# A change to a kernel

A Trainium2 kernel in raw Bass. Each change is traced through the code before it is run; then its result is given, and at the end why.

## The inputs

From the reference program:

~~~python
D_MODEL = 2048
BATCH = 1
SEQ = 256
DEPTH = 2
N_META = 16
HEAD_DIM = 64
SSM_WIDTH = D_MODEL // 2
SSM_GROUP = 16
SSM_GROUPS = SSM_WIDTH // SSM_GROUP
SSM_STATE = 64
FOX_WIDTH = D_MODEL // 4
FOX_HEADS = FOX_WIDTH // HEAD_DIM
DSA_WIDTH = D_MODEL - SSM_WIDTH - FOX_WIDTH
DSA_HEADS = DSA_WIDTH // HEAD_DIM
KV_RANK = D_MODEL // 16
IDX_HEADS = 16
IDX_DIM = 64
TOPK_MAX = 256
ROPE_THETA = 500000.0
ROT_DIM = HEAD_DIM // 4
D_FF = 11 * D_MODEL // 4
CONV_WIDTH = 3
Q_BLOCK = 128
LN_EPS = 1e-5
RMS_EPS = 1e-6
NEG_INF = -1e30
DT_MIN = 0.001
DT_MAX = 0.1
ALPHA = (2.0 * DEPTH) ** 0.25
BETA = (8.0 * DEPTH) ** -0.25
IN_SPLITS = (SSM_WIDTH, FOX_WIDTH, FOX_WIDTH, FOX_WIDTH, FOX_HEADS, DSA_WIDTH, KV_RANK,
             IDX_HEADS * IDX_DIM, IDX_DIM, IDX_HEADS)
IN_WIDTH = sum(IN_SPLITS)
SPLIT_POINTS = tuple(int(s) for s in np.cumsum(IN_SPLITS)[:-1])
GROUP_SPLIT_POINTS = (SSM_WIDTH, SSM_WIDTH + FOX_WIDTH)
kernel_name = 'hybrid_s5_fox_dsa_trunk'
~~~

The reference program's inputs, by name, type and shape:

~~~text
x: float32 [1, 256, 2048]
meta_tokens: float32 [16, 2048]
ln_in_g: float32 [2048]
ln_in_b: float32 [2048]
w_in: float32 [2, 2048, 4312]
ssm_lam_re: float32 [2, 64, 64]
ssm_lam_im: float32 [2, 64, 64]
ssm_log_dt: float32 [2, 64]
ssm_b_re: float32 [2, 64, 64, 16]
ssm_b_im: float32 [2, 64, 64, 16]
ssm_c_re: float32 [2, 64, 16, 64]
ssm_c_im: float32 [2, 64, 16, 64]
ssm_d: float32 [2, 1024]
ssm_glu_w: float32 [2, 1024, 1024]
ssm_glu_b: float32 [2, 1024]
fox_f_bias: float32 [2, 8]
kv_norm_g: float32 [2, 128]
w_kv_up: float32 [2, 128, 1024]
mix_norm_g: float32 [2, 2048]
w_out: float32 [2, 2048, 2048]
ln1_g: float32 [2, 2048]
ln1_b: float32 [2, 2048]
w_up: float32 [2, 2048, 11264]
conv_w: float32 [2, 3, 11264]
conv_b: float32 [2, 11264]
w_down: float32 [2, 5632, 2048]
ln2_g: float32 [2, 2048]
ln2_b: float32 [2, 2048]
~~~

## The kernel

This version passes the check below. Parts that the changes do not touch are left out, as marked.

~~~python
from contextlib import ExitStack
import concourse.bass as bass
import numpy as np
from concourse import mybir
F32 = mybir.dt.float32
F32R = mybir.dt.float32r
ALU = mybir.AluOpType
ACT = mybir.ActivationFunctionType
AX_X = mybir.AxisListType.X
P = 128
D_MODEL, SEQ, N_META, DEPTH = 2048, 256, 16, 2
NT = SEQ + N_META
HEAD = 64
SSM_W, GROUP, STATE = D_MODEL // 2, 16, 64
HEADS = 8
KV_RANK = 128
IDX_HEADS = 16
TOPK = min(256, SEQ // 4)
D_FF = 11 * D_MODEL // 4
ALPHA = (2.0 * DEPTH) ** 0.25
LN_EPS, RMS_EPS = 1e-5, 1e-6
NEG = -1e30
HALF_PI = 1.5707963
TAKEN = -3e38
SCALE = HEAD ** -0.5
TWO_PI_LOW = 6.283185
ROUND = 12582912.0
DT = D_MODEL // P
FT = D_FF // P
UT = SSM_W // P
ST = SSM_W // GROUP * STATE // P
MASK_T = 96
QT = [(s, min(MASK_T, NT - s)) for s in range(0, NT, MASK_T)]
NQ = len(QT)
KB = 4
SLOTS = 4
PHASES = {"in": (18, DT // KB, 1), "glu": (4, UT // KB, 4), "out": (8, DT // KB, 2),
          "up": (FT, DT // KB, 2), "down": (8, FT // KB, 4)}
SPLIT = ("in", "out", "up", "down")
BLOCKS_PER_LAYER = sum(g * b for g, b, _ in PHASES.values())
GROUPS_PER_LAYER = sum(g for g, _, _ in PHASES.values())
SPLIT_PER_LAYER = sum(PHASES[p][0] * PHASES[p][1] for p in SPLIT)
def first_block(layer, phase):
    names = list(PHASES)
    return layer * BLOCKS_PER_LAYER + sum(PHASES[n][0] * PHASES[n][1] for n in names[:names.index(phase)])
def first_group(layer, phase):
    names = list(PHASES)
    return layer * GROUPS_PER_LAYER + sum(PHASES[n][0] for n in names[:names.index(phase)])
def first_split(layer, phase):
    return layer * SPLIT_PER_LAYER + sum(PHASES[n][0] * PHASES[n][1] for n in SPLIT[:SPLIT.index(phase)])
def first_low(layer, phase):
    mine = ("in",) if phase == "in" else ("out", "up", "down")
    size = {p: PHASES[p][0] * PHASES[p][1] for p in mine}
    return layer * sum(size.values()) + sum(size[p] for p in mine[:mine.index(phase)])
U0, IQ0, CKV, FFIW, IK, PADT, DQ0, FK0, FV0, FQ0 = 0, 8, 16, 17, 18, 19, 20, 24, 28, 32
PAIRS = ST // 2
GROUPS_IN = PHASES["in"][0]
STEPS = GROUPS_IN
ROPE_STEPS = {4: (0, 1), 5: (2, 3), 6: (4, 5), 7: (6, 7), 9: (8,), 10: (9, 10), 11: (11, 12), 16: (13, 14), 17: (15, 16)}
ROPES = 17
MS_STEP = 8
KV_STEPS = {12: (0, 1), 13: (2, 3), 14: (4, 5), 15: (6, 7)}
GATE_STEP = 10
IN_BLOCKS = PHASES["in"][0] * PHASES["in"][1]
CHUNKS = DT // 2
LAST_T0 = (N_META - 2, N_META)
UNITS = 2 * HEADS * NQ
V_BANKS = (4, 5, 7, 0, 1, 3)
GATE_NORM = 3
FOX_NORM = UNITS // 2 + 2
CONST = {}
# ... lines 72 to 76 left out
CONST_COLS = _at
PARAM = {}
# ... lines 79 to 86 left out
PARAM_COLS = _at
def hybrid_trunk(nc, x, stream, consts, params, ssm_b, ssm_c, w_kv, out):
    with ExitStack() as ctx:
        def sem(name):
            return ctx.enter_context(nc.semaphore(name))
        base = (nc.sbuf_base + 63) // 64 * 64
        cursor = {"at": base}
        def place(name, shape, dt=F32, at=None):
            size = 4 * int(np.prod(shape[1:]))
            where = cursor["at"] if at is None else at
            t = nc.alloc_sbuf_tensor_at(name, shape, dt, offset=where)
            if at is None:
                cursor["at"] += (size + 31) // 32 * 32
            return t, where + (size + 31) // 32 * 32
        h, _ = place("h", [P, DT, NT])
        x_lo, _ = place("x_lo", [P, DT, NT], F32R, at=base)
        raw_at = cursor["at"]
        raw, _ = place("raw", [P, SLOTS, KB, 2 * P])
        in_lo, _ = place("in_lo", [P, SLOTS, KB, 2 * P], F32R, at=raw_at)
        w_hi, _ = place("w_hi", [P, SLOTS, KB, 2 * P], F32R)
        par, _ = place("par", [P, PARAM_COLS])
        ones, _ = place("ones_p", [P, P])
        rstd, _ = place("rstd", [P, NT])
        low = cursor["at"]
        x_hi, e = place("x_hi", [P, DT, NT], F32R, at=low)
        high = e
        g_hi, e = place("g_hi", [P, FT, NT], F32R, at=high)
        g_lo, ffn_end = place("g_lo", [P, FT, NT], F32R, at=e)
        squares, _ = place("squares", [P, DT, NT], at=high)
        conv, e = place("conv", [P, 2, 2, NT], at=ffn_end)
        gate, e = place("gate", [P, 2, NT], at=e)
        prod, e = place("prod", [P, 2, NT], at=e)
        cpar, e = place("cpar", [P, 2, 8], at=e)
        w_lo, e = place("w_lo", [P, SLOTS, KB, 2 * P], F32R, at=e)
        w_lo_end = e
        hsum, _ = place("hsum", [P, 2, NT], at=ffn_end)
        assert e <= nc.sbuf_usable_end, (e, nc.sbuf_usable_end)
        end = nc.sbuf_usable_end
        proj, e = place("proj", [P, 36, NT], at=high)
        kv, e = place("kv", [P, 8, NT], at=e)
        y_lo = [place("gated_lo", [P, UT, NT], F32R, at=high)[0], place("attended_lo", [P, UT, NT], F32R, at=e)[0]]
        yssm, e = place("yssm", [P, UT, NT], at=e)
# ... lines 129 to 132 left out
        causal_r, e = place("causal_r", [P, MASK_T], F32R, at=e)
        sel_r, e = place("sel_r", [P, 2 * HEADS], F32R, at=e)
        mixer_end = e
        v_tok, e = place("v_tok", [P, 2, NQ, 512], at=mixer_end)
        y_tok, e = place("y_tok", [P, 2, NQ, 512], at=e)
        gate_sq, _ = place("gate_sq", [P, UT, NT], at=e - UT * NT * 4)
        work, e2 = place("work", [P, 2, NQ, NT], at=e)
# ... lines 140 to 147 left out
        y_at = (end - DT * NT * 4) // 32 * 32
        assert e <= y_at and w_lo_end <= y_at
        y_hi, e = place("y_hi", [P, DT, NT], F32R, at=y_at)
        table, e = place("table", [P, 2, 4, 2, NT], at=mixer_end)
        turns, e = place("turns", [P, 2, 2, NT], at=e)
        states, e = place("states", [P, 2, 2, 2, NT], at=e)
        side, e = place("side", [P, 2, NT], at=e)
        rot, e = place("rot", [P, 4, 2, 2, NT], at=e)
        b_st, e = place("b_st", [P, 2, UT, P], at=e)
        c_st, e = place("c_st", [P, 2, ST, 32], at=e)
        fgate, e = place("fgate", [8, 2, NT], at=e)
        cum, e = place("cum", [P, NT], F32R, at=e)
        assert y_at + UT * NT * 4 <= e - NT * 4 and e <= end, (e, end)
        ps = ctx.enter_context(nc.psum_tensor("ps", [P, 8, 512], F32))
        def const(name, rows=P, cols=None):
            at, n = CONST[name]
            return cst[0:rows, at:at + (cols or n)]
        def rope_tile(r):
            if r < 9:
                return proj[:, IQ0 + r if r < 8 else IK, :]
            return proj[:, DQ0 + r - 9, :] if r < 13 else kv[:, r - 13, :]
        def w_low(phase, slot):
            return (in_lo if phase == "in" else w_lo)[:, slot, :, :]
        def param(name, at, n=1, rows=P):
            o = PARAM[name][0] + at
            return par[0:rows, o:o + n]
# ... lines 174 to 177 left out
        x_loaded, par_loaded, mix_loaded, ones_made = sem("x_loaded"), sem("par_loaded"), sem("mix_loaded"), sem("ones_made")
        mean_made, centered, squared, var_made, dev_made = (sem(n) for n in (
            "mean_made", "centered", "squared", "var_made", "dev_made"))
        h_summed, sq_summed, scaled = sem("h_summed"), sem("sq_summed"), sem("scaled")
        h_made, xhi_made, xlo_made = sem("h_made"), sem("xhi_made"), sem("xlo_made")
        dt_made, freq_made, trig_made, c_made = (sem(n) for n in ("dt_made", "freq_made", "trig_made", "c_made"))
        turns_made, table_made, bu_made, bu_read, s_made, s_used, abs_made, y_read = (sem(n) for n in (
# ... lines 185 to 225 left out
            def low_part(l, n, loop=0):
                b = first_block(l, "in") + n
                slot = b % SLOTS
                pool.wait_ge(hi_made, loop + (first_split(l, "in") + n + 1))
                nc.gpsimd.tensor_tensor(w_low("in", slot), raw[:, slot, :, :], w_hi[:, slot, :, :].bitcast(F32),
                                        ALU.subtract).then_inc(in_lo_made, 1)
# ... lines 232 to 245 left out
        def _(pe):
            def products(l, phase, rhs, ready, t0=0):
                groups, blocks, body = PHASES[phase]
                b0, g0 = first_block(l, phase), first_group(l, phase)
                s0 = first_low(l, phase)
                with pe.Fori(0, groups // body) as it:
                    for g in range(body):
                        pe.wait_ge(psum_free, it * body + g0 + g + 1)
                        for b in range(blocks):
                            n = g * blocks + b
                            slot = (b0 + n) % SLOTS
                            pe.wait_ge(lo_made, it * (body * blocks) + (s0 + n + 1))
                            split_block(phase, slot, b, 2 * (g % 2), blocks * KB, rhs, ready if g == 0 else None, t0)
            def split_block(phase, slot, b, bank, tiles, rhs, ready=None, t0=0):
                lo_w = w_low(phase, slot)
                for kk in range(KB):
                    k = b * KB + kk
                    if ready and k % 2 == 0:
                        pe.wait_ge(*ready(k))
                    hi, lo = (part[:, t0:NT] for part in rhs(k))
                    for j in range(2):
                        acc = ps[:, bank + j, t0:NT]
                        cols = slice(j * P, j * P + P)
                        pe.matmul(acc, lo_w[:, kk, cols], hi, start=k == 0, stop=False)
                        pe.matmul(acc, w_hi[:, slot, kk, cols], lo, start=False, stop=False)
                        mm = pe.matmul(acc, w_hi[:, slot, kk, cols], hi, start=False, stop=k == tiles - 1)
                mm.then_inc(block_used, 1)
            def x_parts(k):
                return x_hi[:, k, :], x_lo[:, k, :]
            def layer_norm_sums(n):
                tiles = [hsum[:, k, :] for k in range(2)] if n else [h[:, k, :] for k in range(DT)]
                if n:
                    pe.wait_ge(h_summed, 8 * (n + 1))
                for k, tile in enumerate(tiles):
                    mm = pe.matmul(ps[:, 4, 0:NT], ones[:, :], tile, start=k == 0, stop=k == len(tiles) - 1)
                mm.then_inc(mean_made, 1)
                pe.wait_ge(sq_summed, n + 1)
                for k in range(2):
                    mm = pe.matmul(ps[:, 5, 0:NT], ones[:, :], squares[:, k, :], start=k == 0, stop=k == 1)
                mm.then_inc(var_made, 1)
            def state_inputs(l, pr):
                for e in range(2):
                    t = 2 * pr + e
                    rows = slice(32 * (t % 4), 32 * (t % 4) + 32)
                    for c in range(2):
                        mm = pe.matmul(ps[:, 4 + 2 * e + c, 0:NT], b_st[rows, c, t // 4, :],
                                       proj[rows, U0 + t // 4, :], start=True, stop=True)
                mm.then_inc(bu_made, 1)
            def state_outputs(l, pr):
                m = pr // 2
                if pr % 2 == 0 and l * UT + m:
                    pe.wait_ge(y_read, l * UT + m)
                pe.wait_ge(s_made, l * PAIRS + pr + 1)
                for e in range(2):
# ... lines 300 to 305 left out
            def in_blocks(l, g, blocks):
                if blocks[0] == 0:
                    pe.wait_ge(psum_free, first_group(l, "in") + g + 2)
                for b in blocks:
                    pe.wait_ge(in_lo_made, first_low(l, "in") + 4 * g + b + 1)
                    split_block("in", (first_block(l, "in") + 4 * g + b) % SLOTS, b, 0, DT, x_parts,
                                (lambda k: (xlo_made, CHUNKS * 2 * l + k // 2 + 1)) if g == 0 else None)
# ... lines 313 to 354 left out
            def prob_transposes(l, n):
                q = n % NQ
                qs, qn = QT[q]
                pe.wait_ge(prob_made, l * 48 + n + 1)
                if n >= 1:
                    pe.wait_ge(pt_made, l * 48 + n)
                for c in range(q + 1):
                    ks, kn = QT[c]
                    at = (q - c) * MASK_T
                    mm = pe.transpose(ps[0:kn, 6, at:at + qn], probs[0:qn, n % 2, ks:ks + kn], const("ident", qn, qn))
                mm.then_inc(ptr_made, 1)
# ... lines 366 to 376 left out
            def transpose_values(l):
                for n in range(2 * NQ):
                    ks, kn = QT[n % NQ]
                    for t in range(4):
                        src = proj[:, FV0 + t, ks:ks + kn] if n < NQ else kv[:, 4 + t, ks:ks + kn]
                        mm = pe.transpose(ps[0:kn, V_BANKS[n], t * P:t * P + P], src, const("ident"))
                    mm.then_inc(vt_made, 1)
            def index_scores(l, n):
                j, q = n // NQ, n % NQ
                qs, qn = QT[q]
                b = slice(64 * (j % 2), 64 * (j % 2) + 64)
                if n >= 4:
                    pe.wait_ge(idx_relu, l * 48 + n - 3)
                pe.matmul(ps[0:qn, 4 + n % 4, 0:qs + qn], proj[b, IQ0 + j // 2, qs:qs + qn],
                          proj[b, IK, 0:qs + qn], start=True, stop=True).then_inc(idx_mm, 1)
            def gate_group(l, g):
                pe.wait_ge(psum_free, first_group(l, "glu") + g + 1)
                for b in range(2):
                    n = 2 * g + b
                    pe.wait_ge(w_loaded[n % SLOTS], ((first_block(l, "glu") + n) // SLOTS + 1) * 16)
                    for kk in range(KB):
                        for j in range(2):
                            k = b * KB + kk
                            mm = pe.matmul(ps[:, 2 * (g % 2) + j, 0:NT], raw[:, n % SLOTS, kk, j * P:j * P + P],
                                           yssm[:, k, :], start=k == 0, stop=k == 7)
                    mm.then_inc(block_used, 1)
            def output_transposes(l, kind, q):
                n = kind * NQ + q
                qs, qn = QT[q]
                pe.wait_ge(ynorm, 6 * l + n + 1)
                if n >= 2:
                    pe.wait_ge(yt_made, 6 * l + n - 1)
                for t in range(4):
                    mm = pe.transpose(ps[:, 1 + 3 * kind + n % 2, t * MASK_T:t * MASK_T + qn],
                                      y_tok[0:qn, kind, q, t * P:t * P + P], const("ident", qn, qn))
                mm.then_inc(yt_mm, 1)
            pe.wait_ge(ones_made, 1)
            pe.wait_ge(x_loaded, 16)
            layer_norm_sums(0)
            for l in range(DEPTH):
                ln = 2 * l + 1
                in_blocks(l, 0, range(4))
# ... lines 419 to 476 left out
                products(l, "down", lambda k: (g_hi[:, k, :], g_lo[:, k, :]), lambda k: (g_made, FT * l + k + 2),
                         LAST_T0[1] if l == DEPTH - 1 else 0)
                pe.wait_ge(psum_free, first_group(l, "down") + 8 + 2)
                layer_norm_sums(ln + 1)
        @block.scalar
        def _(act):
            def cast(l, phase, n, loop=0):
                b = first_block(l, phase) + n
                slot = b % SLOTS
                act.wait_ge(w_loaded[slot], loop * (16 // SLOTS) + (b // SLOTS + 1) * 16)
                if b >= SLOTS:
                    act.wait_ge(block_used, loop + (b - SLOTS + 1))
                act.activation(w_hi[:, slot, :, :], raw[:, slot, :, :], ACT.Copy).then_inc(hi_made, 1)
            def layer_norm(n, gain, shift):
                for c in range(4):
                    act.wait_ge(centered, 4 * n + c + 1)
                    act.activation(squares[:, 4 * c:4 * c + 4, :], h[:, 4 * c:4 * c + 4, :], ACT.Square).then_inc(squared, 1)
                act.wait_ge(var_made, n + 1)
                act.activation(rstd[:, :], ps[:, 5, 0:NT], ACT.Sqrt, bias=LN_EPS, scale=1.0 / D_MODEL).then_inc(dev_made, 1)
                for c in range(CHUNKS):
                    act.wait_ge(scaled, CHUNKS * n + c + 1)
                    for k in range(2 * c, 2 * c + 2):
                        last = act.activation(h[:, k, :], h[:, k, :], ACT.Identity, bias=param(shift[0], shift[1] + k),
                                              scale=param(gain[0], gain[1] + k))
                    last.then_inc(h_made, 1)
                    if n < 2 * DEPTH:
                        act.wait_ge(h_made, CHUNKS * n + c + 1)
                        act.activation(x_hi[:, 2 * c:2 * c + 2, :], h[:, 2 * c:2 * c + 2, :], ACT.Copy).then_inc(xhi_made, 1)
            act.wait_ge(x_loaded, 16)
            for n in range(SLOTS):
                cast(0, "in", n)
            act.wait_ge(par_loaded, 16)
            layer_norm(0, ("ln_in_g", 0), ("ln_in_b", 0))
            for l in range(DEPTH):
                ln = 2 * l + 1
                act.activation(small[:, 0, :], param("log_dt", l * ST, ST), ACT.Exp).then_inc(dt_made, 1)
                cast(l, "in", 4)
                act.wait_ge(freq_made, l + 1)
                act.activation(small[:, 4, :], small[:, 1, :], ACT.Exp).then_inc(trig_made, 1)
                act.activation(small[:, 5, :], small[:, 3, :], ACT.Sin, scale=TWO_PI_LOW).then_inc(trig_made, 1)
                act.activation(small[:, 6, :], small[:, 7, :], ACT.Sin, bias=HALF_PI, scale=-TWO_PI_LOW).then_inc(trig_made, 1)
                def read_group(g):
                    act.wait_ge(block_used, first_block(l, "in") + 4 * (g + 1))
                    act.activation(proj[:, 2 * g:2 * g + 2, :], ps[:, 0:2, 0:NT], ACT.Copy).then_inc(psum_free, 1)
# ... lines 521 to 567 left out
                def gate_out(g):
                    if g < 4:
                        act.wait_ge(block_used, first_block(l, "glu") + 2 * (g + 1))
                        for j in range(2):
                            sg = act.activation(proj[:, 2 * g + j, :], ps[:, 2 * (g % 2) + j, 0:NT], ACT.Sigmoid,
                                                bias=param("glu_b", l * UT + 2 * g + j))
                        sg.then_inc(psum_free, 1)
                    if g:
                        act.wait_ge(glu_made, 4 * l + g)
                        act.activation(gate_sq[:, 2 * g - 2:2 * g, :], proj[:, 2 * g - 2:2 * g, :], ACT.Square).then_inc(glu_sq, 1)
# ... lines 578 to 587 left out
                def output_squares(kind, q):
                    n = 6 * l + NQ * kind + q
                    qn = QT[q][1]
                    act.wait_ge(o_read, l * UNITS + (kind + 1) * UNITS // 2)
                    if n:
                        act.wait_ge(ysq, n)
                    act.activation(relu[0:qn, 0:2, 0:256], y_tok[0:qn, kind, q, :].rearrange("p (a b) -> p a b", a=2), ACT.Square,
                                   accum_out=stat[0:qn, 3, NQ * kind + q:NQ * kind + q + 1]).then_inc(ysq, 1)
                def output_deviations(kind):
                    act.wait_ge(ysq, 6 * l + NQ * (kind + 1))
                    for q in range(NQ):
                        n = NQ * kind + q
                        qn = QT[q][1]
                        act.activation(stat[0:qn, 4, n:n + 1], stat[0:qn, 3, n:n + 1], ACT.Sqrt, bias=RMS_EPS,
                                       scale=1.0 / 512).then_inc(ysd, 1)
                def high_part(c):
                    if c < 2:
                        act.wait_ge(ymul, 2 * l + c + 1)
                    else:
                        act.wait_ge(yt_made, 6 * l + NQ * (c - 1))
                    src = proj[:, 4 * c:4 * c + 4, :] if c < 2 else yssm[:, 4 * c - 8:4 * c - 4, :]
                    act.activation(y_hi[:, 4 * c:4 * c + 4, :], src, ACT.Copy).then_inc(yhi_made, 1)
# ... lines 610 to 642 left out
                high_part(3)
                for n in range(SLOTS, PHASES["out"][0] * PHASES["out"][1]):
                    cast(l, "out", n)
                for n in range(4):
                    cast(l, "up", n)
                layer_norm(ln, ("ln1_g", l * DT), ("ln1_b", l * DT))
                def convolve(g, odd, i=0):
                    n = FT * l + g
                    conv_at = PARAM["conv"][0] + n * 8
                    if isinstance(i, int):
                        src = par_t(conv_at + 8 * i)
                    else:
                        src = par[:, bass.ds(i * 8 + conv_at, 8)]
                    act.activation(cpar[:, odd, :], src, ACT.Copy).then_inc(cpar_made, 1)
                    act.wait_ge(cpar_made, i + n + 1)
                    act.wait_ge(block_used, i * 4 + (first_block(l, "up") + 4 * (g + 1)))
                    for j in range(2):
                        act.activation(conv[:, odd, j, :], ps[:, 2 * odd + j, 0:NT], ACT.Identity,
                                       bias=cpar[:, odd, j:j + 1], scale=cpar[:, odd, 2 + j:3 + j]).then_inc(conv_a, 1)
                    act.wait_ge(psum_free, i + (first_group(l, "up") + g + 3))
                    act.activation(gate[:, odd, :], conv[:, odd, 1, :], ACT.Silu).then_inc(gate_made, 1)
                def par_t(at):
                    return par[:, at:at + 8]
# ... lines 666 to 673 left out
                for n in range(4):
                    cast(l, "down", n)
                convolve(FT - 1, 1)
                for n in range(4, PHASES["down"][0] * PHASES["down"][1]):
                    cast(l, "down", n)
                if l + 1 < DEPTH:
                    for n in range(SLOTS):
                        cast(l + 1, "in", n)
                layer_norm(ln + 1, ("ln2_g", l * DT), ("ln2_b", l * DT))
        @block.vector
        def _(dve):
            steps = {"n": 0}
            def mark(ins):
                steps["n"] += 1
                ins.then_inc(dve_step, 1)
                return steps["n"]
            def after(n=None):
                dve.wait_ge(dve_step, steps["n"] if n is None else n)
            def spread(ap, n):
                return ap.unsqueeze(1).to_broadcast([ap.shape[0], n, ap.shape[1]])
            def low_part(l, phase, n, loop=0):
                b = first_block(l, phase) + n
                slot = b % SLOTS
                dve.wait_ge(hi_made, loop + (first_split(l, phase) + n + 1))
                dve.tensor_tensor(w_lo[:, slot, :, :], raw[:, slot, :, :], w_hi[:, slot, :, :].bitcast(F32),
                                  ALU.subtract).then_inc(lo_made, 1)
            def layer_norm(n):
                dve.wait_ge(mean_made, n + 1)
                for c in range(4):
                    h4 = h[:, 4 * c:4 * c + 4, :]
                    dve.scalar_tensor_tensor(out=h4, in0=spread(ps[:, 4, 0:NT], 4), scalar=-1.0 / D_MODEL, in1=h4,
                                             op0=ALU.mult, op1=ALU.add).then_inc(centered, 1)
                for c in range(1, 4):
                    dve.wait_ge(squared, 4 * n + c + 1)
                    if c > 1:
                        after()
                    mark(dve.tensor_tensor(squares[:, 0:4, :], squares[:, 0:4, :], squares[:, 4 * c:4 * c + 4, :], ALU.add))
                after()
                dve.tensor_tensor(squares[:, 0:2, :], squares[:, 0:2, :], squares[:, 2:4, :], ALU.add).then_inc(sq_summed, 1)
                dve.wait_ge(dev_made, n + 1)
                mark(dve.reciprocal(rstd[:, :], rstd[:, :]))
                after()
                def scale(c):
                    h2 = h[:, 2 * c:2 * c + 2, :]
                    dve.tensor_tensor(h2, h2, spread(rstd[:, :], 2), ALU.mult).then_inc(scaled, 1)
                for c in range(CHUNKS + 2):
                    if c < CHUNKS:
                        scale(c)
                    if c >= 2 and n < 2 * DEPTH:
                        dve.wait_ge(xhi_made, CHUNKS * n + c - 1)
                        t = slice(2 * c - 4, 2 * c - 2)
                        dve.tensor_tensor(x_lo[:, t, :], h[:, t, :], x_hi[:, t, :].bitcast(F32),
                                          ALU.subtract).then_inc(xlo_made, 1)
            def residual(l, phase, g):
                blocks = PHASES[phase][1]
                dve.wait_ge(block_used, first_block(l, phase) + blocks * (g + 1))
                h2 = h[:, 2 * g:2 * g + 2, :]
                dve.scalar_tensor_tensor(out=h2, in0=x_lo[:, 2 * g:2 * g + 2, :].bitcast(F32), scalar=ALPHA, in1=ps[:, 2 * (g % 2):2 * (g % 2) + 2, 0:NT],
                                         op0=ALU.mult, op1=ALU.add).then_inc(psum_free, 1)
                dve.wait_ge(psum_free, first_group(l, phase) + g + 3)
                mark(dve.scalar_tensor_tensor(out=h2, in0=x_hi[:, 2 * g:2 * g + 2, :].bitcast(F32), scalar=ALPHA, in1=h2,
                                              op0=ALU.mult, op1=ALU.add))
                after()
                n = 8 * (2 * l + 1 + (phase == "down")) + g
                dve.wait_ge(h_summed, n)
                if g == 0:
                    dve.tensor_copy(hsum[:, :, :], h2).then_inc(h_summed, 1)
                else:
                    dve.tensor_tensor(hsum[:, :, :], hsum[:, :, :], h2, ALU.add).then_inc(h_summed, 1)
            def turns_of(l, pr):
                r = l * 16 + pr
                if r >= 1:
                    dve.wait_ge(table_made, r)
                for e in range(2):
                    mark(dve.tensor_scalar(turns[:, 0, e, :], const("time"), small[:, 3, 2 * pr + e:2 * pr + e + 1],
                                           None, ALU.mult))
                after()
                mark(dve.tensor_scalar(turns[:, 1, :, :], turns[:, 0, :, :], ROUND, ROUND, ALU.add, ALU.subtract))
                after()
                dve.tensor_tensor(turns[:, 0, :, :], turns[:, 0, :, :], turns[:, 1, :, :], ALU.subtract).then_inc(turns_made, 1)
            def scan_pair(l, pr):
                r = l * 16 + pr
# ... lines 756 to 787 left out
            def read_state_output(l, m):
                dve.wait_ge(s_used, l * 16 + 2 * m + 2)
                dve.scalar_tensor_tensor(out=yssm[:, m, :], in0=proj[:, U0 + m, :], scalar=param("d_skip", l * UT + m),
                                         in1=ps[:, 2, 0:NT], op0=ALU.mult, op1=ALU.add).then_inc(y_read, 1)
            dve.memset(hsum[:, :, :], 0.0).then_inc(h_summed, 8)
            dve.memset(rstd[:, :], 0.0).then_inc(psum_free, 2)
            dve.wait_ge(x_loaded, 16)
            dve.wait_ge(par_loaded, 16)
            layer_norm(0)
            for l in range(DEPTH):
# ... lines 798 to 849 left out
                def rope(r):
                    dve.wait_ge(rot_made, l * ROPES + r + 1)
                    mark(dve.tensor_tensor(side[:, 0, :], ps[:, 3, 0:NT], const("rope_s"), ALU.mult))
                    mark(dve.tensor_tensor(rope_tile(r), rope_tile(r), const("rope_c"), ALU.mult))
                    after()
                    dve.tensor_tensor(rope_tile(r), rope_tile(r), side[:, 0, :], ALU.add).then_inc(roped, 1)
# ... lines 856 to 904 left out
                def gate_apply(g):
                    dve.wait_ge(psum_free, first_group(l, "glu") + g + 3)
                    y2 = proj[:, 2 * g:2 * g + 2, :]
                    dve.tensor_tensor(y2, y2, yssm[:, 2 * g:2 * g + 2, :], ALU.mult).then_inc(glu_made, 1)
# ... lines 909 to 931 left out
                def top_scores(rnd):
                    for q, (qs, qn) in enumerate(QT):
                        after(marks[q])
                        marks[q] = mark(dve.max(top8[0:qn, q, :], work[0:qn, rnd % 2, q, 0:qs + qn]))
                    for q, (qs, qn) in enumerate(QT):
                        after(marks[q])
                        marks[q] = mark(dve.match_replace(work[0:qn, 1 - rnd % 2, q, 0:qs + qn], top8[0:qn, q, :],
                                                          work[0:qn, rnd % 2, q, 0:qs + qn], TAKEN))
# ... lines 940 to 951 left out
                def output_scale(kind, q):
                    n = kind * NQ + q
                    qn = QT[q][1]
                    dve.wait_ge(ysd, 6 * l + n + 1)
                    mark(dve.reciprocal(stat[0:qn, 4, n:n + 1], stat[0:qn, 4, n:n + 1]))
                    after()
                    y = y_tok[0:qn, kind, q, :]
                    dve.tensor_scalar(y, y, stat[0:qn, 4, n:n + 1], None, ALU.mult).then_inc(ynorm, 1)
                def output_read(kind, q):
                    n = kind * NQ + q
                    qs, qn = QT[q]
                    dve.wait_ge(yt_mm, 6 * l + n + 1)
                    for t in range(4):
                        last = dve.tensor_scalar(yssm[:, 4 * kind + t, qs:qs + qn], ps[:, 1 + 3 * kind + n % 2, t * MASK_T:t * MASK_T + qn],
                                                 param("mix_g", l * DT + UT + 4 * kind + t), None, ALU.mult)
                        if t == 3:
                            last.then_inc(yt_made, 1)
                def low_y(c):
                    dve.wait_ge(yhi_made, 4 * l + c + 1)
                    src = proj[:, 4 * c:4 * c + 4, :] if c < 2 else yssm[:, 4 * c - 8:4 * c - 4, :]
                    dve.tensor_tensor(y_lo[c // 2][:, 4 * (c % 2):4 * (c % 2) + 4, :], src, y_hi[:, 4 * c:4 * c + 4, :].bitcast(F32),
                                      ALU.subtract).then_inc(ylo_made, 1)
# ... lines 974 to 1026 left out
                            low_part(l, "out", 4 * g + n)
                    if g:
                        residual(l, "out", g - 1)
                for n in range(4):
                    low_part(l, "up", n)
                residual(l, "out", 7)
                layer_norm(ln)
                def convolve(g, odd, i=0):
                    n = FT * l + g
                    cv = conv[:, odd, :, :]
                    dve.wait_ge(conv_a, i * 2 + 2 * n + 2)
                    for tap in (1, 2):
                        if tap == 2:
                            dve.wait_ge(conv1_made, i * 2 + 2 * n + 2)
                        for j in range(2):
                            last = dve.scalar_tensor_tensor(
                                out=cv[:, j, tap:NT], in0=ps[:, 2 * odd + j, 0:NT - tap],
                                scalar=cpar[:, odd, 2 + 2 * tap + j:3 + 2 * tap + j], in1=cv[:, j, tap:NT],
                                op0=ALU.mult, op1=ALU.add)
                            if tap == 1:
                                last.then_inc(conv1_made, 1)
                    last.then_inc(psum_free, 1)
                    dve.wait_ge(gate_made, i + n + 1)
                    hi = g_hi[:, g:g + 1, :] if isinstance(i, int) else g_hi[:, bass.ds(i + g, 1), :]
                    lo = g_lo[:, g:g + 1, :] if isinstance(i, int) else g_lo[:, bass.ds(i + g, 1), :]
                    pr_ = prod[:, odd:odd + 1, :]
                    dve.tensor_tensor(pr_, gate[:, odd:odd + 1, :], cv[:, 0:1, :], ALU.mult).then_inc(prod_made, 1)
                    dve.tensor_tensor(hi, gate[:, odd:odd + 1, :], cv[:, 0:1, :], ALU.mult).then_inc(ghi_made, 1)
                    dve.wait_ge(prod_made, i + n + 1)
                    dve.wait_ge(ghi_made, i + n + 1)
                    dve.tensor_tensor(lo, pr_, hi.bitcast(F32), ALU.subtract).then_inc(g_made, 1)
# ... lines 1058 to 1069 left out
                for g in range(8):
                    for n in range(4, blocks + 4):
                        if g * blocks + n < 8 * blocks:
                            low_part(l, "down", g * blocks + n)
                    residual(l, "down", g)
                layer_norm(ln + 1)
def feature_major(a):
    t, f = a.shape
    return a.T.reshape(f // P, P, t).transpose(1, 0, 2)
def blocks_of(w):
    k, m = w.shape
    return w.reshape(k // (KB * P), KB, P, m // (2 * P), 2 * P).transpose(3, 0, 2, 1, 4).reshape(-1, P, KB * 2 * P)
def constants():
    c = np.zeros((P, CONST_COLS), np.float32)
    def put(name, a):
        at, n = CONST[name]
        c[:a.shape[0], at:at + n] = a
# ... lines 1087 to 1102 left out
    put("time", np.tile(np.arange(NT) - NT // 2, (P, 1)))
# ... lines 1104 to 1115 left out
        at = np.cumsum([0, 1024, 512, 512, 512, 8, 512, 128, 1024, 64, 16])
# ... lines 1117 to 1125 left out
    def put(name, a):
        o, n = PARAM[name]
        params[:a.shape[0], o:o + n] = a
    def tiles(a):
        return a.reshape(-1, P).T
# ... lines 1131 to 1152 left out
def kernel(**inputs):
    import concourse.bacc as bacc
    from concourse.bass_utils import run_bass_kernel_spmd
    arrays = lay_out({n: np.asarray(a) for n, a in inputs.items()})
    nc = bacc.Bacc("TRN2", target_bir_lowering=False, num_devices=1)
    aps = {n: nc.dram_tensor(n, a.shape, F32, kind="ExternalInput").ap() for n, a in arrays.items()}
    out = nc.dram_tensor("out", (P, DT, NT), F32, kind="ExternalOutput").ap()
    hybrid_trunk(nc, **aps, out=out)
    r = run_bass_kernel_spmd(nc, [arrays], core_ids=[0])
    tokens = np.asarray(r.results[0]["out"]).transpose(2, 1, 0).reshape(NT, D_MODEL)
    return tokens[N_META:][None]
~~~

## The check

Each version is built for the chip and then run in the instruction-level simulator with its race detector on. The run must end, and the outputs must be finite and agree with the reference within bounds. A version can fail by a data race, a semaphore race, a deadlock, NaN or inf, wrong values, a read of memory that it has not written, or a refusal by the build. The simulator fills memory that was never written with NaN and refuses most reads of bytes that still belong to an earlier tile.

## Change 1, to the kernel above

~~~diff
--- before.py
+++ after.py
@@ -34,7 +34,7 @@
 NQ = len(QT)
 KB = 4
 SLOTS = 4
-PHASES = {"in": (18, DT // KB, 1), "glu": (4, UT // KB, 4), "out": (8, DT // KB, 2),
+PHASES = {"in": (18, DT // KB, 1), "glu": (4, UT // KB, 4), "out": (8, DT // KB, 4),
           "up": (FT, DT // KB, 2), "down": (8, FT // KB, 4)}
 SPLIT = ("in", "out", "up", "down")
 BLOCKS_PER_LAYER = sum(g * b for g, b, _ in PHASES.values())
@@ -63,6 +63,7 @@
 GATE_STEP = 10
 IN_BLOCKS = PHASES["in"][0] * PHASES["in"][1]
 CHUNKS = DT // 2
+PIVOT = 3 * DT // 4
 LAST_T0 = (N_META - 2, N_META)
 UNITS = 2 * HEADS * NQ
 V_BANKS = (4, 5, 7, 0, 1, 3)
@@ -112,7 +113,6 @@
         high = e
         g_hi, e = place("g_hi", [P, FT, NT], F32R, at=high)
         g_lo, ffn_end = place("g_lo", [P, FT, NT], F32R, at=e)
-        squares, _ = place("squares", [P, DT, NT], at=high)
         conv, e = place("conv", [P, 2, 2, NT], at=ffn_end)
         gate, e = place("gate", [P, 2, NT], at=e)
         prod, e = place("prod", [P, 2, NT], at=e)
@@ -122,6 +122,9 @@
         hsum, _ = place("hsum", [P, 2, NT], at=ffn_end)
         assert e <= nc.sbuf_usable_end, (e, nc.sbuf_usable_end)
         end = nc.sbuf_usable_end
+        sq_first, _ = place("sq_first", [P, DT, NT], at=high)
+        sq_down, e = place("sq_down", [P, DT, NT], at=w_lo_end)
+        assert e <= end, (e, end)
         proj, e = place("proj", [P, 36, NT], at=high)
         kv, e = place("kv", [P, 8, NT], at=e)
         y_lo = [place("gated_lo", [P, UT, NT], F32R, at=high)[0], place("attended_lo", [P, UT, NT], F32R, at=e)[0]]
@@ -133,6 +136,7 @@
         causal_r, e = place("causal_r", [P, MASK_T], F32R, at=e)
         sel_r, e = place("sel_r", [P, 2 * HEADS], F32R, at=e)
         mixer_end = e
+        sq_out, _ = place("sq_out", [P, DT, NT], at=mixer_end)
         v_tok, e = place("v_tok", [P, 2, NQ, 512], at=mixer_end)
         y_tok, e = place("y_tok", [P, 2, NQ, 512], at=e)
         gate_sq, _ = place("gate_sq", [P, UT, NT], at=e - UT * NT * 4)
@@ -148,13 +152,13 @@
         y_at = (end - DT * NT * 4) // 32 * 32
         assert e <= y_at and w_lo_end <= y_at
         y_hi, e = place("y_hi", [P, DT, NT], F32R, at=y_at)
-        table, e = place("table", [P, 2, 4, 2, NT], at=mixer_end)
+        b_st, e = place("b_st", [P, 2, UT, P], at=mixer_end)
+        c_st, e = place("c_st", [P, 2, ST, 32], at=e)
+        table, e = place("table", [P, 2, 4, 2, NT], at=e)
         turns, e = place("turns", [P, 2, 2, NT], at=e)
         states, e = place("states", [P, 2, 2, 2, NT], at=e)
         side, e = place("side", [P, 2, NT], at=e)
         rot, e = place("rot", [P, 4, 2, 2, NT], at=e)
-        b_st, e = place("b_st", [P, 2, UT, P], at=e)
-        c_st, e = place("c_st", [P, 2, ST, 32], at=e)
         fgate, e = place("fgate", [8, 2, NT], at=e)
         cum, e = place("cum", [P, NT], F32R, at=e)
         assert y_at + UT * NT * 4 <= e - NT * 4 and e <= end, (e, end)
@@ -166,6 +170,12 @@
             if r < 9:
                 return proj[:, IQ0 + r if r < 8 else IK, :]
             return proj[:, DQ0 + r - 9, :] if r < 13 else kv[:, r - 13, :]
+        def squares_of(n):
+            return (sq_down if n % 2 == 0 else sq_out) if n else sq_first
+        def chunk(c):
+            return slice(4 * c, 4 * c + 4) if c < PIVOT // 4 else slice(PIVOT + 2 * c - 6, PIVOT + 2 * c - 4)
+        def norm_base(n):
+            return 5 * n - 1 if n else 0
         def w_low(phase, slot):
             return (in_lo if phase == "in" else w_lo)[:, slot, :, :]
         def param(name, at, n=1, rows=P):
@@ -178,6 +188,7 @@
         x_loaded, par_loaded, mix_loaded, ones_made = sem("x_loaded"), sem("par_loaded"), sem("mix_loaded"), sem("ones_made")
         mean_made, centered, squared, var_made, dev_made = (sem(n) for n in (
             "mean_made", "centered", "squared", "var_made", "dev_made"))
+        pivot_made, spread_made = sem("pivot_made"), sem("spread_made")
         h_summed, sq_summed, scaled = sem("h_summed"), sem("sq_summed"), sem("scaled")
         h_made, xhi_made, xlo_made = sem("h_made"), sem("xhi_made"), sem("xlo_made")
         dt_made, freq_made, trig_made, c_made = (sem(n) for n in ("dt_made", "freq_made", "trig_made", "c_made"))
@@ -256,6 +267,11 @@
                             slot = (b0 + n) % SLOTS
                             pe.wait_ge(lo_made, it * (body * blocks) + (s0 + n + 1))
                             split_block(phase, slot, b, 2 * (g % 2), blocks * KB, rhs, ready if g == 0 else None, t0)
+                        if phase != "up" and g == 2:
+                            pe.wait_ge(h_summed, it * body + (PIVOT // 2 * (2 * l + (phase == "down")) + 2))
+                            for k in range(2):
+                                mm = pe.matmul(ps[:, 4, 0:NT], ones[:, :], hsum[:, k, :], start=k == 0, stop=k == 1)
+                            mm.then_inc(pivot_made, 1)
             def split_block(phase, slot, b, bank, tiles, rhs, ready=None, t0=0):
                 lo_w = w_low(phase, slot)
                 for kk in range(KB):
@@ -272,16 +288,26 @@
                 mm.then_inc(block_used, 1)
             def x_parts(k):
                 return x_hi[:, k, :], x_lo[:, k, :]
+            def first_norm_sums():
+                for k in range(DT):
+                    mm = pe.matmul(ps[:, 4, 0:NT], ones[:, :], h[:, k, :], start=k == 0, stop=k == DT - 1)
+                mm.then_inc(mean_made, 1)
+                pe.wait_ge(sq_summed, 1)
+                for k in range(2):
+                    mm = pe.matmul(ps[:, 6, 0:NT], ones[:, :], sq_first[:, k, :], start=k == 0, stop=k == 1)
+                mm.then_inc(var_made, 1)
             def layer_norm_sums(n):
-                tiles = [hsum[:, k, :] for k in range(2)] if n else [h[:, k, :] for k in range(DT)]
-                if n:
-                    pe.wait_ge(h_summed, 8 * (n + 1))
-                for k, tile in enumerate(tiles):
-                    mm = pe.matmul(ps[:, 4, 0:NT], ones[:, :], tile, start=k == 0, stop=k == len(tiles) - 1)
+                for g in range(PIVOT // 2, 8):
+                    pe.wait_ge(centered, norm_base(n) + 4 + g - PIVOT // 2)
+                    for k in range(2 * g, 2 * g + 2):
+                        mm = pe.matmul(ps[:, 5, 0:NT], ones[:, :], h[:, k, :], start=k == PIVOT, stop=k == DT - 1)
                 mm.then_inc(mean_made, 1)
                 pe.wait_ge(sq_summed, n + 1)
-                for k in range(2):
-                    mm = pe.matmul(ps[:, 5, 0:NT], ones[:, :], squares[:, k, :], start=k == 0, stop=k == 1)
+                for k in range(4):
+                    if k == 2:
+                        pe.wait_ge(squared, norm_base(n) + 5)
+                    tile = squares_of(n)[:, k if k < 2 else DT - 4 + k, :]
+                    mm = pe.matmul(ps[:, 6, 0:NT], ones[:, :], tile, start=k == 0, stop=k == 3)
                 mm.then_inc(var_made, 1)
             def state_inputs(l, pr):
                 for e in range(2):
@@ -412,7 +438,7 @@
                 mm.then_inc(yt_mm, 1)
             pe.wait_ge(ones_made, 1)
             pe.wait_ge(x_loaded, 16)
-            layer_norm_sums(0)
+            first_norm_sums()
             for l in range(DEPTH):
                 ln = 2 * l + 1
                 in_blocks(l, 0, range(4))
@@ -488,11 +514,16 @@
                     act.wait_ge(block_used, loop + (b - SLOTS + 1))
                 act.activation(w_hi[:, slot, :, :], raw[:, slot, :, :], ACT.Copy).then_inc(hi_made, 1)
             def layer_norm(n, gain, shift):
-                for c in range(4):
-                    act.wait_ge(centered, 4 * n + c + 1)
-                    act.activation(squares[:, 4 * c:4 * c + 4, :], h[:, 4 * c:4 * c + 4, :], ACT.Square).then_inc(squared, 1)
-                act.wait_ge(var_made, n + 1)
-                act.activation(rstd[:, :], ps[:, 5, 0:NT], ACT.Sqrt, bias=LN_EPS, scale=1.0 / D_MODEL).then_inc(dev_made, 1)
+                if n == 0:
+                    for c in range(4):
+                        act.wait_ge(centered, c + 1)
+                        act.activation(sq_first[:, 4 * c:4 * c + 4, :], h[:, 4 * c:4 * c + 4, :], ACT.Square).then_inc(squared, 1)
+                    act.wait_ge(var_made, 1)
+                    act.activation(rstd[:, :], ps[:, 6, 0:NT], ACT.Sqrt, bias=LN_EPS, scale=1.0 / D_MODEL).then_inc(dev_made, 1)
+                else:
+                    pivot_square(n, 4)
+                    act.wait_ge(spread_made, n)
+                    act.activation(rstd[:, :], rstd[:, :], ACT.Sqrt, bias=LN_EPS).then_inc(dev_made, 1)
                 for c in range(CHUNKS):
                     act.wait_ge(scaled, CHUNKS * n + c + 1)
                     for k in range(2 * c, 2 * c + 2):
@@ -502,6 +533,10 @@
                     if n < 2 * DEPTH:
                         act.wait_ge(h_made, CHUNKS * n + c + 1)
                         act.activation(x_hi[:, 2 * c:2 * c + 2, :], h[:, 2 * c:2 * c + 2, :], ACT.Copy).then_inc(xhi_made, 1)
+            def pivot_square(n, c):
+                t = chunk(c)
+                act.wait_ge(centered, norm_base(n) + c + 1)
+                act.activation(squares_of(n)[:, t, :], h[:, t, :], ACT.Square).then_inc(squared, 1)
             act.wait_ge(x_loaded, 16)
             for n in range(SLOTS):
                 cast(0, "in", n)
@@ -643,6 +678,8 @@
                 high_part(3)
                 for n in range(SLOTS, PHASES["out"][0] * PHASES["out"][1]):
                     cast(l, "out", n)
+                for c in range(4):
+                    pivot_square(ln, c)
                 for n in range(4):
                     cast(l, "up", n)
                 layer_norm(ln, ("ln1_g", l * DT), ("ln1_b", l * DT))
@@ -674,8 +711,11 @@
                 for n in range(4):
                     cast(l, "down", n)
                 convolve(FT - 1, 1)
-                for n in range(4, PHASES["down"][0] * PHASES["down"][1]):
+                blocks = PHASES["down"][1]
+                for n in range(4, 8 * blocks):
                     cast(l, "down", n)
+                    if 7 * blocks + 4 <= n < 7 * blocks + 8:
+                        pivot_square(ln + 1, n - 7 * blocks - 4)
                 if l + 1 < DEPTH:
                     for n in range(SLOTS):
                         cast(l + 1, "in", n)
@@ -697,28 +737,71 @@
                 dve.wait_ge(hi_made, loop + (first_split(l, phase) + n + 1))
                 dve.tensor_tensor(w_lo[:, slot, :, :], raw[:, slot, :, :], w_hi[:, slot, :, :].bitcast(F32),
                                   ALU.subtract).then_inc(lo_made, 1)
-            def layer_norm(n):
-                dve.wait_ge(mean_made, n + 1)
+            def first_norm_stats():
+                dve.wait_ge(mean_made, 1)
                 for c in range(4):
                     h4 = h[:, 4 * c:4 * c + 4, :]
                     dve.scalar_tensor_tensor(out=h4, in0=spread(ps[:, 4, 0:NT], 4), scalar=-1.0 / D_MODEL, in1=h4,
                                              op0=ALU.mult, op1=ALU.add).then_inc(centered, 1)
                 for c in range(1, 4):
-                    dve.wait_ge(squared, 4 * n + c + 1)
+                    dve.wait_ge(squared, c + 1)
                     if c > 1:
                         after()
-                    mark(dve.tensor_tensor(squares[:, 0:4, :], squares[:, 0:4, :], squares[:, 4 * c:4 * c + 4, :], ALU.add))
-                after()
-                dve.tensor_tensor(squares[:, 0:2, :], squares[:, 0:2, :], squares[:, 2:4, :], ALU.add).then_inc(sq_summed, 1)
+                    mark(dve.tensor_tensor(sq_first[:, 0:4, :], sq_first[:, 0:4, :], sq_first[:, 4 * c:4 * c + 4, :], ALU.add))
+                after()
+                dve.tensor_tensor(sq_first[:, 0:2, :], sq_first[:, 0:2, :], sq_first[:, 2:4, :], ALU.add).then_inc(sq_summed, 1)
+            def take_pivot(n, c):
+                t = chunk(c)
+                dve.wait_ge(pivot_made, 2 * n)
+                after()
+                dve.scalar_tensor_tensor(out=h[:, t, :], in0=spread(ps[:, 4, 0:NT], t.stop - t.start), scalar=-1.0 / (P * PIVOT),
+                                         in1=h[:, t, :], op0=ALU.mult, op1=ALU.add).then_inc(centered, 1)
+            def fold_squares(n, c):
+                sq = squares_of(n)
+                dve.wait_ge(squared, norm_base(n) + c + 1)
+                if c > 1:
+                    after()
+                if c < 3:
+                    mark(dve.tensor_tensor(sq[:, 0:4, :], sq[:, 0:4, :], sq[:, 4 * c:4 * c + 4, :], ALU.add))
+                else:
+                    mark(dve.tensor_tensor(sq[:, 0:2, :], sq[:, 0:2, :], sq[:, 2:4, :], ALU.add))
+                    after()
+                    dve.tensor_tensor(sq[:, 0:2, :], sq[:, 0:2, :], sq[:, PIVOT:PIVOT + 2, :], ALU.add).then_inc(sq_summed, 1)
+            def layer_norm(n, between=()):
+                if n:
+                    take_pivot(n, 4)
+                    for work_ in between[:2]:
+                        work_()
+                    shift, shift_sq = squares_of(n)[:, 4, :], squares_of(n)[:, 5, :]
+                    dve.wait_ge(sq_summed, n + 1)
+                    dve.wait_ge(mean_made, n + 1)
+                    mark(dve.tensor_scalar(shift, ps[:, 5, 0:NT], -1.0 / D_MODEL, None, ALU.mult))
+                    after()
+                    mark(dve.tensor_tensor(shift_sq, shift, shift, ALU.mult))
+                    def unshift(c):
+                        h4 = h[:, 4 * c:4 * c + 4, :]
+                        return mark(dve.tensor_tensor(h4, h4, spread(shift, 4), ALU.add))
+                    unshifted = [unshift(0)]
+                    dve.wait_ge(var_made, n + 1)
+                    after()
+                    dve.scalar_tensor_tensor(out=rstd[:, :], in0=ps[:, 6, 0:NT], scalar=1.0 / D_MODEL, in1=shift_sq,
+                                             op0=ALU.mult, op1=ALU.subtract).then_inc(spread_made, 1)
+                    for work_ in between[2:]:
+                        work_()
+                    unshifted.append(unshift(1))
+                else:
+                    first_norm_stats()
                 dve.wait_ge(dev_made, n + 1)
                 mark(dve.reciprocal(rstd[:, :], rstd[:, :]))
                 after()
-                def scale(c):
-                    h2 = h[:, 2 * c:2 * c + 2, :]
-                    dve.tensor_tensor(h2, h2, spread(rstd[:, :], 2), ALU.mult).then_inc(scaled, 1)
                 for c in range(CHUNKS + 2):
                     if c < CHUNKS:
-                        scale(c)
+                        if n and c in (2, 4):
+                            unshifted.append(unshift(c // 2 + 1))
+                        if n and c % 2 == 0:
+                            after(unshifted[c // 2])
+                        h2 = h[:, 2 * c:2 * c + 2, :]
+                        dve.tensor_tensor(h2, h2, spread(rstd[:, :], 2), ALU.mult).then_inc(scaled, 1)
                     if c >= 2 and n < 2 * DEPTH:
                         dve.wait_ge(xhi_made, CHUNKS * n + c - 1)
                         t = slice(2 * c - 4, 2 * c - 2)
@@ -728,18 +811,20 @@
                 blocks = PHASES[phase][1]
                 dve.wait_ge(block_used, first_block(l, phase) + blocks * (g + 1))
                 h2 = h[:, 2 * g:2 * g + 2, :]
-                dve.scalar_tensor_tensor(out=h2, in0=x_lo[:, 2 * g:2 * g + 2, :].bitcast(F32), scalar=ALPHA, in1=ps[:, 2 * (g % 2):2 * (g % 2) + 2, 0:NT],
+                dve.scalar_tensor_tensor(out=h2, in0=x_lo[:, 2 * g:2 * g + 2, :].bitcast(F32), scalar=ALPHA,
+                                         in1=ps[:, 2 * (g % 2):2 * (g % 2) + 2, 0:NT],
                                          op0=ALU.mult, op1=ALU.add).then_inc(psum_free, 1)
                 dve.wait_ge(psum_free, first_group(l, phase) + g + 3)
                 mark(dve.scalar_tensor_tensor(out=h2, in0=x_hi[:, 2 * g:2 * g + 2, :].bitcast(F32), scalar=ALPHA, in1=h2,
                                               op0=ALU.mult, op1=ALU.add))
-                after()
-                n = 8 * (2 * l + 1 + (phase == "down")) + g
-                dve.wait_ge(h_summed, n)
-                if g == 0:
-                    dve.tensor_copy(hsum[:, :, :], h2).then_inc(h_summed, 1)
-                else:
-                    dve.tensor_tensor(hsum[:, :, :], hsum[:, :, :], h2, ALU.add).then_inc(h_summed, 1)
+                if g < PIVOT // 2:
+                    after()
+                    n = PIVOT // 2 * (2 * l + (phase == "down")) + g
+                    if g == 0:
+                        dve.tensor_copy(hsum[:, :, :], h2).then_inc(h_summed, 1)
+                    else:
+                        dve.wait_ge(h_summed, n)
+                        dve.tensor_tensor(hsum[:, :, :], hsum[:, :, :], h2, ALU.add).then_inc(h_summed, 1)
             def turns_of(l, pr):
                 r = l * 16 + pr
                 if r >= 1:
@@ -789,7 +874,6 @@
                 dve.wait_ge(s_used, l * 16 + 2 * m + 2)
                 dve.scalar_tensor_tensor(out=yssm[:, m, :], in0=proj[:, U0 + m, :], scalar=param("d_skip", l * UT + m),
                                          in1=ps[:, 2, 0:NT], op0=ALU.mult, op1=ALU.add).then_inc(y_read, 1)
-            dve.memset(hsum[:, :, :], 0.0).then_inc(h_summed, 8)
             dve.memset(rstd[:, :], 0.0).then_inc(psum_free, 2)
             dve.wait_ge(x_loaded, 16)
             dve.wait_ge(par_loaded, 16)
@@ -1027,10 +1111,12 @@
                             low_part(l, "out", 4 * g + n)
                     if g:
                         residual(l, "out", g - 1)
-                for n in range(4):
-                    low_part(l, "up", n)
+                for c in range(4):
+                    take_pivot(ln, c)
+                for c in range(1, 4):
+                    fold_squares(ln, c)
                 residual(l, "out", 7)
-                layer_norm(ln)
+                layer_norm(ln, [lambda n=n: low_part(l, "up", n) for n in range(4)])
                 def convolve(g, odd, i=0):
                     n = FT * l + g
                     cv = conv[:, odd, :, :]
@@ -1071,6 +1157,10 @@
                     for n in range(4, blocks + 4):
                         if g * blocks + n < 8 * blocks:
                             low_part(l, "down", g * blocks + n)
+                        if g == 7 and n < 8:
+                            take_pivot(ln + 1, n - 4)
+                        if g == 7 and 8 <= n < 11:
+                            fold_squares(ln + 1, n - 7)
                     residual(l, "down", g)
                 layer_norm(ln + 1)
 def feature_major(a):
~~~

### Trace

1. The hunks, in order.
   - "out" body goes from 2 to 4. `PIVOT = 12` is added.
   - `squares` is split into `sq_first` (at `high`), `sq_down` (at `w_lo_end`) and `sq_out` (at `mixer_end`). `b_st` and `c_st` move to `mixer_end`.
   - New helpers are `squares_of`, `chunk` and `norm_base`. New semaphores are `pivot_made` and `spread_made`.
   - `products` gains two matmuls from `hsum` into bank 4 at `g == 2`.
   - PE norm sums use bank 5 for the mean shift and bank 6 for the squares.
   - ACT gains `pivot_square`, and its Sqrt reads `rstd` in place.
   - DVE gains `take_pivot`, `fold_squares`, the unshift and the `between` work. `residual` sums `hsum` only for g < 6. The `hsum` memset with its increment of 8 goes.

2. Group counts. "out" has 8 groups, so body 4 gives 2 trips. "down" also has body 4. At `g == 2`, trip 0 is group 2 and trip 1 is group 6. `pivot_made` therefore rises by 2 per phase: 2 after norm 1, 4 after norm 2. `dve.wait_ge(pivot_made, 2 * n)` matches the second of each pair. Bank choice `2 * (g % 2)` is unchanged by body 4.

3. Space. `squares` was 16 × 272 × 4 = 17408 bytes, and `sq_down` is the same at `w_lo_end`. `assert ... w_lo_end <= y_at` with `y_at = (end - 17408) // 32 * 32` gives w_lo_end + 17408 <= end, so the new assert holds. `sq_out` covers `v_tok` and part of `y_tok`, both consumed before the "out" products finish. The mixer tail total is unchanged by the reordering. The wait on the load into `b_st` lies in lines left out.

4. `h_summed` values. m = 2l + (phase is down). `residual(g)` for g = 0..5 raises it from 6m to 6m+6. The PE wait is `it * body + (6 * m + 2)`: 6m+2 on trip 0 and 6m+6 on trip 1. With the memset gone the base 0 agrees. Layer 0 "out" gives 2 and 6, "down" 8 and 12; layer 1 "down" gives 20 and 24. The values can all be reached.

5. Is the `hsum` read on trip 1 safe? After 6m+6 the next writer is the following phase's `residual(0)`, a `tensor_copy` with no `h_summed` wait. DVE has by then passed `take_pivot`, which waits on `pivot_made`, so that write is ordered behind the read.

6. Is the `hsum` read on trip 0 safe? The PE lines are `split_block(...)`, ending `mm.then_inc(block_used, 1)`, then `pe.wait_ge(h_summed, 6m+2)`, then matmuls reading `hsum[:, k, :]`. The value 6m+2 comes from `residual(1)`. The next writer is `residual(2)`, since 2 < 6: `dve.tensor_tensor(hsum[:, :, :], hsum[:, :, :], h2, ALU.add)`.

   Its waits are `block_used >= first_block + blocks * 3`, `psum_free` (raised by its own instruction), `after()` (DVE's own step) and `h_summed >= 6m+2` (DVE's own). The `block_used` value is reached by the last matmul of group 2, which PE issues before the pivot matmuls. None of these waits needs the pivot matmuls.

7. Could an earlier DVE wait cover it by transitivity? DVE's `g` loop of "down" is printed whole. At g = 2, `low_part` runs for n = 4..14, so blocks 26..36. `low_part(36)` waits for cast 36, which waits on `block_used` reaching 36 - 4 + 1 = 33 blocks of the phase. That is 3 × 11, exactly the end of group 2, the same increment as in step 6. The first increment behind the pivot is block 34's. `pivot_made` is not read until g = 7. So after block 33, PE is free to read `hsum` and DVE is free to rewrite it, with no semaphore between them.

   The usual durations favour PE, because DVE has a `low_part` and two residual ops first. That is timing only. The Trainium skill's overview states that engines run in parallel and meet only through semaphores, and calls unsynchronised access to the same memory a real hazard.

8. Does it matter that trip 0's sum is discarded? Group 6 overwrites bank 4 with `start=k == 0`, and DVE reads only after both increments, so values would survive. The accesses to `hsum` still conflict: a PE read against a DVE write. In "out", `residual(2)` follows the `low_part` calls of loop step 3, whose range is partly left out, so that phase is not decided here. "down" of layer 0 suffices.

9. Deadlock in "down" at g = 7? ACT does cast 81, then `pivot_square(0)`; DVE does `low_part(81)`, then `take_pivot(0)`. The pairs continue to cast 84. Cast 85 needs `pivot_square(3)`, which follows `take_pivot(3)` at n = 7, before `low_part(85)`. Folds at n = 8, 9, 10 want `squared` at norm_base + 2, 3 and 4, all already issued by ACT. This interlocks without a cycle.

10. Norm counts. `norm_base(1)` = 4 and `norm_base(2)` = 9: four increments for norm 0, five for each later norm. PE waits on `centered` base + 4 and + 5. Chunks 3 and 4 are tiles 12:14 and 14:16, matching groups 6 and 7.

11. Values. After the pivot the first twelve tiles sum to zero, so the bank 5 sum of tiles 12..15 over 2048 is the remaining mean. Folding gathers tiles 0..11 and 12:14 into two tiles; PE adds 14 and 15. E[x²] - shift² is the variance. `shift` reuses tiles 4 and 5 after their fold. `unshift` follows `mean_made`, and ACT's squares were awaited through `squared`. `unshift(3)` on tiles 12:16 runs after `dev_made`, which follows ACT's last square of 14:16.

12. Operands. `tensor_scalar` from bank 5 and `scalar_tensor_tensor` with bank 6 each have one PSUM tensor input, as the Trainium skill's PSUM page requires for VectorE. `rstd` is rewritten before Sqrt under `spread_made`, and read back under `dev_made`.

13. Weighing. Counts, space and arithmetic hold. The fault is the trip-0 read of `hsum` in `products`, unordered with `residual(2)`'s write on every schedule in the printed "down" code. A detector that looks for ordering should report it; one that looks only at overlap in time might not. The forecast is a data race on `hsum`.

Verdict before the run: it fails with a data race (chance of passing: 25 in 100).

### Result

The version failed with a data race.

~~~text
RaceCondition: Single-core race (core 0)
WRITE(hsum_65) without proper synchronization with prior op READ(hsum_65) which is PE instruction #2690, but this WRITE is only synchronized with PE instructions through #2689.
Prior Instruction I-3650 :  PE Matmult wait:S[h_summed]>=R[PE_tmp_3647] out=[dt.float32@ps_set+2048:[[4096, 128], [1, 272]]] in=[dt.float32@hsum_65_set:[[544, 128], [1, 272]], dt.float32@ones_p_55_set:[[128, 128], [1, 128]]] start_tensor_calc=True stop_tensor_calc=False tile_size=(128, 128) tile_position=(0, 0) 
Current Instruction I-14725 : DVE TensorTensor wait:S[h_summed]>=2 out=[dt.float32@hsum_65_set:[[544, 128], [1, 544]]] in=[dt.float32@hsum_65_set:[[544, 128], [1, 544]], dt.float32@h_49_set+1088:[[4352, 128], [1, 544]]] op=AluOpType.add  update:S[h_summed]++1
~~~

## Trying a fix

Steps 6 and 7 found this. The DVE write waits `h_summed` >= 2 and reads `h` at 1088 = 4 * 272, so it is layer 0 "out" `residual(2)`. PE #2690 is trip 0's first pivot matmul; `block_used` covers only #2689. `residual(2)` must await `pivot_made` in every phase.

~~~diff
--- before.py
+++ after.py
@@ -825,4 +825,6 @@
                     else:
                         dve.wait_ge(h_summed, n)
+                        if g == 2:
+                            dve.wait_ge(pivot_made, 2 * (2 * l + (phase == "down")) + 1)
                         dve.tensor_tensor(hsum[:, :, :], hsum[:, :, :], h2, ALU.add).then_inc(h_summed, 1)
             def turns_of(l, pr):
~~~

The waits become 1, 3, 5 and 7, reached by the second trip-0 matmul, so both `hsum` reads precede the rewrite. That matmul needs only group 2 and `residual(1)`, both earlier, so no cycle appears. The next `pivot_made` increment needs `residual(5)`, behind the wait. The main risk is a hidden fault in left-out lines, likely the load into the moved `b_st` and `c_st`, which may guard their old place. Chance of passing: 77 in 100.

The patched version passed the check.

The run confirms that the added wait removes the reported race and leaves no other that the check finds; the patched version was not run on a chip. The patch cures the fault: the rewrite is now ordered behind both trip-0 reads. It gives up the overlap of `residual(2)`'s `hsum` add, and of the DVE work queued behind it, with trip 0's pivot matmuls. A body of 8 with the read at `g == 6` would drop that read, with new counts. The forecast's risk about `b_st` and `c_st` was a guess at left-out lines.

## Why change 1 failed

The deciding rule is the message's: a write must be ordered after the earlier read. The TensorE page says matmuls complete in program order, so one increment covers both reads.

The original kernel read `hsum` only after eight sums, and `mean_made` held later writers.

By the code a chip's output would not suffer (not run): trip 1 restarts bank 4 and `take_pivot` waits for `2 * n`. The missing order is real, but it touches only a sum that is thrown away, so the patch changes no result.

The trace in hindsight. The trace's forecast was right, and steps 6 and 7 decided it.

Step 5 has one false statement: "the next writer is the following phase's `residual(0)`". `conv` and `hsum` both start at `ffn_end`, so after "out" ACT's `convolve` writes those bytes first. Its "up" `block_used` wait puts it behind the pivot reads. After layer 0's "down" the next layer's mixer tiles, which are placed over the same bytes, may also be written before `residual(0)`; their lines are partly left out, and the patched run found no race on them. Step 5's safe finding stands.

Step 8 left "out" undecided because of left-out lines; the message shows the race there, in layer 0. The "down" pair is likely the same race but is not reported; the patched version's wait covers both phases. The result also settles step 13's doubt about the detector: missing order was reported.

To carry over. When a loop body puts a new read after the instruction that signals a group finished, check that the next writer of the buffer is ordered behind the read, directly or through other engines, by the read's own increment or, for a compute instruction's read, by that of a later compute instruction or drain on the same engine. Check this on every trip, even a trip whose result is discarded.
